# FFN gate/up projections of the odd chunks rewritten as seven half-size products, with new weight staging and a shared slot ring

A Trainium2 kernel in Tile, reviewed for correctness before it was run.

## The reference

~~~python
import math
import jax, jax.numpy as jnp
from jax import lax
import numpy as np
D_MODEL = 1024
BATCH = 1
SEQ = 256
DEPTH = 2
CHUNK = 64
Q_BLOCK = 128
ROPE_THETA = 500000.0
EPS = 1e-6
NEG_INF = -1e30
TINY = 1e-30
D_FF = 2816
MLA_HEADS = 4
MLA_NOPE = 128
MLA_ROPE = 64
MLA_V = 128
MLA_Q_RANK = 384
MLA_KV_RANK = 256
HG_HEADS = 4
HG_DK = 128
HG_DV = 128
DF_HEADS = 8
DF_DH = 64
DF_ROT = DF_DH // 4
N_EVEN = (DEPTH + 1) // 2
N_ODD = DEPTH // 2
EVEN_SPLITS = (MLA_Q_RANK, MLA_KV_RANK, MLA_ROPE, HG_HEADS * HG_DK, HG_HEADS * HG_DK, HG_HEADS * HG_DV, HG_HEADS * HG_DV)
EVEN_IN = sum(EVEN_SPLITS)
EVEN_MIX = MLA_HEADS * MLA_V + HG_HEADS * HG_DV
ODD_IN = 3 * DF_HEADS * 2 * DF_DH
ODD_MIX = DF_HEADS * 2 * DF_DH
kernel_name = 'hybrid_mla_hgrn2_diffattn_macaron'
def rms_norm(x, g):
    xf = x.astype(jnp.float32)
    y = xf * lax.rsqrt(jnp.mean(xf * xf, axis=-1, keepdims=True) + EPS)
    return (y * g.astype(jnp.float32)).astype(x.dtype)
def rope_tables(positions, dim):
    inv_freq = ROPE_THETA ** (-jnp.arange(0, dim, 2, dtype=jnp.float32) / dim)
    ang = positions.astype(jnp.float32)[..., None] * inv_freq
    return jnp.cos(ang), jnp.sin(ang)
def apply_rope(x, cos, sin):
    half = cos.shape[-1]
    shape = cos.shape[:2] + (1,) * (x.ndim - 3) + (half,)
    c = cos.reshape(shape)
    s = sin.reshape(shape)
    xf = x.astype(jnp.float32)
    x1, x2 = xf[..., :half], xf[..., half:]
    return jnp.concatenate([x1 * c - x2 * s, x2 * c + x1 * s], axis=-1).astype(x.dtype)
def partial_rope(x, cos, sin):
    rot = 2 * cos.shape[-1]
    return jnp.concatenate([apply_rope(x[..., :rot], cos, sin), x[..., rot:]], axis=-1)
def swiglu(x, w_gate, w_up, w_down):
    return (jax.nn.silu(x @ w_gate) * (x @ w_up)) @ w_down
def block_causal_mask(blk, seq):
    q_idx = blk * Q_BLOCK + jnp.arange(Q_BLOCK)
    k_idx = jnp.arange(seq)
    return (k_idx[None, :] // CHUNK) <= (q_idx[:, None] // CHUNK)
def to_query_blocks(t):
    b, s = t.shape[:2]
    return jnp.moveaxis(t.reshape((b, s // Q_BLOCK, Q_BLOCK) + t.shape[2:]), 1, 0)
def from_query_blocks(o):
    nb, b, qb = o.shape[:3]
    return jnp.moveaxis(o, 0, 1).reshape((b, nb * qb) + o.shape[3:])
def chunk_causal_attention(q, k, v, scale):
    seq = k.shape[1]
    def one_block(args):
        qb, blk = args
        s = jnp.einsum('bqhd,bkhd->bhqk', qb, k).astype(jnp.float32) * scale
        s = jnp.where(block_causal_mask(blk, seq), s, NEG_INF)
        p = jax.nn.softmax(s, axis=-1).astype(v.dtype)
        return jnp.einsum('bhqk,bkhd->bqhd', p, v)
    o = lax.map(one_block, (to_query_blocks(q), jnp.arange(seq // Q_BLOCK)))
    return from_query_blocks(o)
def chunk_causal_diff_attention(q, k, v, lam, scale):
    seq = k.shape[1]
    def one_block(args):
        qb, blk = args
        s = jnp.einsum('bqhcd,bkhcd->bchqk', qb, k).astype(jnp.float32) * scale
        s = jnp.where(block_causal_mask(blk, seq), s, NEG_INF)
        p = jax.nn.softmax(s, axis=-1)
        p = (p[:, 0] - lam * p[:, 1]).astype(v.dtype)
        return jnp.einsum('bhqk,bkhd->bqhd', p, v)
    o = lax.map(one_block, (to_query_blocks(q), jnp.arange(seq // Q_BLOCK)))
    return from_query_blocks(o)
def hgrn2_chunkwise(q, k, logf, v):
    b_, s_, h_, dk = q.shape
    dv = v.shape[-1]
    n = s_ // CHUNK
    def to_chunks(t):
        return jnp.moveaxis(t.reshape(b_, n, CHUNK, h_, t.shape[-1]), (1, 3), (0, 2))
    tril = jnp.tril(jnp.ones((CHUNK, CHUNK), dtype=bool))[:, :, None]
    def step(state, inp):
        qc, kc, gc, vc = inp
        bcum = jnp.cumsum(gc, axis=2)
        o_inter = jnp.einsum('bhtk,bhkv->bhtv', qc * jnp.exp(bcum), state)
        rel = bcum[:, :, :, None, :] - bcum[:, :, None, :, :]
        decay = jnp.where(tril, jnp.exp(jnp.where(tril, rel, 0.0)), 0.0)
        attn = jnp.einsum('bhtk,bhsk,bhtsk->bhts', qc, kc, decay)
        o_intra = jnp.einsum('bhts,bhsv->bhtv', attn, vc)
        b_last = bcum[:, :, -1:, :]
        k_dec = kc * jnp.exp(b_last - bcum)
        new_state = jnp.exp(b_last[:, :, 0, :])[..., None] * state + jnp.einsum('bhsk,bhsv->bhkv', k_dec, vc)
        return new_state, o_inter + o_intra
    init = jnp.zeros((b_, h_, dk, dv), jnp.float32)
    _, o = lax.scan(step, init, (to_chunks(q), to_chunks(k), to_chunks(logf), to_chunks(v)))
    return jnp.moveaxis(o, (0, 2), (1, 3)).reshape(b_, s_, h_, dv)
def even_mixer(h, cos_m, sin_m, w_in, g_q, w_uq, g_kv, w_ukv, lb, g_out, w_out):
    b_, s_, _ = h.shape
    z = h @ w_in
    idx = np.cumsum(EVEN_SPLITS)[:-1].tolist()
    c_q, c_kv, k_pe, hq, hf, hi, hg = jnp.split(z, idx, axis=-1)
    q = (rms_norm(c_q, g_q) @ w_uq).reshape(b_, s_, MLA_HEADS, MLA_NOPE + MLA_ROPE)
    q = jnp.concatenate([q[..., :MLA_NOPE], apply_rope(q[..., MLA_NOPE:], cos_m, sin_m)], axis=-1)
    kv = (rms_norm(c_kv, g_kv) @ w_ukv).reshape(b_, s_, MLA_HEADS, MLA_NOPE + MLA_V)
    k_nope, v = kv[..., :MLA_NOPE], kv[..., MLA_NOPE:]
    k_pe = apply_rope(k_pe.reshape(b_, s_, 1, MLA_ROPE), cos_m, sin_m)
    k = jnp.concatenate([k_nope, jnp.broadcast_to(k_pe, (b_, s_, MLA_HEADS, MLA_ROPE))], axis=-1)
    o_a = chunk_causal_attention(q, k, v, (MLA_NOPE + MLA_ROPE) ** -0.5)
    zf = hf.astype(jnp.float32).reshape(b_, s_, HG_HEADS, HG_DK)
    sig = jax.nn.sigmoid(zf)
    logf = jnp.log(jnp.maximum(lb + (1.0 - lb) * sig, TINY))
    kk = (1.0 - lb) * (1.0 - sig)
    qq = hq.astype(jnp.float32).reshape(b_, s_, HG_HEADS, HG_DK)
    vv = hi.astype(jnp.float32).reshape(b_, s_, HG_HEADS, HG_DV)
    o_b = hgrn2_chunkwise(qq, kk, logf, vv)
    gate = jax.nn.silu(hg.astype(jnp.float32).reshape(b_, s_, HG_HEADS, HG_DV))
    o_b = (rms_norm(o_b, g_out) * gate).astype(h.dtype)
    o = jnp.concatenate([o_a.reshape(b_, s_, -1), o_b.reshape(b_, s_, -1)], axis=-1)
    return o @ w_out
def odd_mixer(h, cos_d, sin_d, w_in, lam_p, g_head, w_out, lambda_init):
    b_, s_, _ = h.shape
    z = h @ w_in
    q, k, v = jnp.split(z, 3, axis=-1)
    q = partial_rope(q.reshape(b_, s_, DF_HEADS, 2, DF_DH), cos_d, sin_d)
    k = partial_rope(k.reshape(b_, s_, DF_HEADS, 2, DF_DH), cos_d, sin_d)
    v = v.reshape(b_, s_, DF_HEADS, 2 * DF_DH)
    lp = lam_p.astype(jnp.float32)
    lam = jnp.exp(jnp.sum(lp[0] * lp[1])) - jnp.exp(jnp.sum(lp[2] * lp[3])) + lambda_init
    o = chunk_causal_diff_attention(q, k, v, lam, DF_DH ** -0.5)
    o = rms_norm(o, g_head) * (1.0 - lambda_init)
    return o.reshape(b_, s_, -1) @ w_out
def setup_inputs(seed: int = 0) -> dict:
    key = jax.random.key(seed)
    ks = jax.random.split(key, 20)
    def nrm(k, shape, fan_in):
        return jax.random.normal(k, shape, jnp.float32) * fan_in ** -0.5
    def gain(k, shape):
        return 1.0 + 0.02 * jax.random.normal(k, shape, jnp.float32)
    x = jax.random.normal(ks[0], (BATCH, SEQ, D_MODEL), jnp.float32)
    offsets = jax.random.randint(ks[1], (BATCH, 1), 0, 64, dtype=jnp.int32) * CHUNK
    positions = (offsets + jnp.arange(SEQ, dtype=jnp.int32)[None, :]).astype(jnp.int32)
    return {
        'x': x,
        'positions': positions,
        'norm_g': gain(ks[2], (DEPTH, 3, 2, D_MODEL)),
        'ffn_w_gate': nrm(ks[3], (DEPTH, 2, D_MODEL, D_FF), D_MODEL),
        'ffn_w_up': nrm(ks[4], (DEPTH, 2, D_MODEL, D_FF), D_MODEL),
        'ffn_w_down': nrm(ks[5], (DEPTH, 2, D_FF, D_MODEL), D_FF),
        'ev_w_in': nrm(ks[6], (N_EVEN, D_MODEL, EVEN_IN), D_MODEL),
        'ev_g_q': gain(ks[7], (N_EVEN, MLA_Q_RANK)),
        'ev_w_uq': nrm(ks[8], (N_EVEN, MLA_Q_RANK, MLA_HEADS * (MLA_NOPE + MLA_ROPE)), MLA_Q_RANK),
        'ev_g_kv': gain(ks[9], (N_EVEN, MLA_KV_RANK)),
        'ev_w_ukv': nrm(ks[10], (N_EVEN, MLA_KV_RANK, MLA_HEADS * (MLA_NOPE + MLA_V)), MLA_KV_RANK),
        'ev_lb_logits': jax.random.normal(ks[11], (N_EVEN, HG_HEADS * HG_DK), jnp.float32),
        'ev_g_out': gain(ks[12], (N_EVEN, HG_HEADS, HG_DV)),
        'ev_w_out': nrm(ks[13], (N_EVEN, EVEN_MIX, D_MODEL), EVEN_MIX),
        'od_w_in': nrm(ks[14], (N_ODD, D_MODEL, ODD_IN), D_MODEL),
        'od_lambda': 0.1 * jax.random.normal(ks[15], (N_ODD, 4, DF_DH), jnp.float32),
        'od_g_head': gain(ks[16], (N_ODD, DF_HEADS, 2 * DF_DH)),
        'od_w_out': nrm(ks[17], (N_ODD, ODD_MIX, D_MODEL), ODD_MIX),
    }
def reference(x, positions, norm_g, ffn_w_gate, ffn_w_up, ffn_w_down, ev_w_in, ev_g_q, ev_w_uq, ev_g_kv, ev_w_ukv, ev_lb_logits, ev_g_out, ev_w_out, od_w_in, od_lambda, od_g_head, od_w_out):
    cos_m, sin_m = rope_tables(positions, MLA_ROPE)
    cos_d, sin_d = rope_tables(positions, DF_ROT)
    lb_w = jax.nn.softmax(ev_lb_logits.astype(jnp.float32), axis=0)
    lb_all = jnp.cumsum(lb_w, axis=0) - lb_w[0:1]
    for l in range(DEPTH):
        g = norm_g[l]
        h = swiglu(rms_norm(x, g[0, 0]), ffn_w_gate[l, 0], ffn_w_up[l, 0], ffn_w_down[l, 0])
        x = x + 0.5 * rms_norm(h, g[0, 1])
        h = rms_norm(x, g[1, 0])
        if l % 2 == 0:
            j = l // 2
            lb = lb_all[j].reshape(HG_HEADS, HG_DK)
            m = even_mixer(h, cos_m, sin_m, ev_w_in[j], ev_g_q[j], ev_w_uq[j], ev_g_kv[j], ev_w_ukv[j], lb, ev_g_out[j], ev_w_out[j])
        else:
            j = l // 2
            lambda_init = 0.8 - 0.6 * math.exp(-0.3 * l)
            m = odd_mixer(h, cos_d, sin_d, od_w_in[j], od_lambda[j], od_g_head[j], od_w_out[j], lambda_init)
        x = x + rms_norm(m, g[1, 1])
        h = swiglu(rms_norm(x, g[2, 0]), ffn_w_gate[l, 1], ffn_w_up[l, 1], ffn_w_down[l, 1])
        x = x + 0.5 * rms_norm(h, g[2, 1])
    return x
_drawn_inputs = setup_inputs
def setup_inputs(seed=0):
    import zlib
    import numpy as np
    out = dict(_drawn_inputs(seed))
    spreads = {}
    factors = {'ev_g_q': 8.0, 'ev_g_kv': 7.046, 'ev_g_out': 3.443, 'od_g_head': 5.406}
    for name, (base, spread) in spreads.items():
        noise = np.random.default_rng([zlib.crc32(name.encode()), seed]).standard_normal(out[name].shape)
        drawn = base * np.exp(spread * noise) if base else spread * noise
        out[name] = __import__('jax').numpy.asarray(drawn.astype(out[name].dtype))
    for name, factor in factors.items():
        out[name] = (out[name] * factor).astype(out[name].dtype)
    return out
~~~

## The kernel before

This version passed the check below.

Parts that the change does not touch are left out, as marked.

~~~python
import math
from contextlib import ExitStack
from fractions import Fraction
import numpy as np
import concourse.bass as bass
import concourse.tile as tile
from concourse import mybir
from concourse.masks import make_identity
from concourse._compat import with_exitstack
F32 = mybir.dt.float32
F32R = mybir.dt.float32r
I32 = mybir.dt.int32
AF = mybir.ActivationFunctionType
ALU = mybir.AluOpType
AX = mybir.AxisListType
PSUM = bass.MemoryType.PSUM
P = 128
D = 1024
KD = D // P
FF = 2816
NT = 2
S = NT * P
EPS = 1e-6
TINY = 1e-30
THETA = 500000.0
LI = 0.8 - 0.6 * math.exp(-0.3)
AHEAD_F = 6
WARM = 7
X1_AT = 2
FIRST_AT = (0, 1)
BUFS_F = 7
CHUNKS = [512, 512, 256, 512, 512, 512]
def _ffn_units(l, j):
    units = []
    c0 = 0
    starts = []
    for w in CHUNKS:
        starts.append((c0, w))
        c0 += w
    def down(ci):
        a, w = starts[ci]
        for f in range(a // P, (a + w) // P, 2):
            units.append(("ffn_w_down", (l, j), f, 2, [(0, D)]))
    for ci, (a, w) in enumerate(starts):
        step = 2048 // w
        for k in range(0, KD, step):
            units.append(("ffn_w_gate", (l, j), k, step, [(a, a + w)]))
        for k in range(0, KD, step):
            units.append(("ffn_w_up", (l, j), k, step, [(a, a + w)]))
        if ci > 0:
            down(ci - 1)
    down(len(CHUNKS) - 1)
    return units
EV_CQ = [(0, 384), (640, 704)]
EV_CKV = [(384, 640)]
EV_HQ = [(704, 1216)]
EV_HF = [(1216, 1728)]
EV_HI = [(1728, 2240)]
EV_HG = [(2240, 2752)]
def _even_units():
    u = []
    def grp(cols):
        n = sum(b - a for a, b in cols)
        step = 8 if n <= 256 else 4
        for k in range(0, KD, step):
            u.append(("ev_w_in", (0,), k, step, cols))
    grp(EV_CQ)
    grp(EV_CKV)
    grp(EV_HF)
    u.append(("ev_w_uq", (0,), 0, 3, [(192 * h, 192 * h + 128) for h in range(4)]))
    u.append(("ev_w_uq", (0,), 0, 3, [(192 * h + 128, 192 * h + 192) for h in range(4)]))
    u.append(("ev_w_ukv", (0,), 0, 2, [(256 * h, 256 * h + 128) for h in range(4)] + [(256 * h + 128, 256 * h + 256) for h in range(4)]))
    grp(EV_HQ)
    grp(EV_HI)
    grp(EV_HG)
    for k in range(0, KD, 2):
        u.append(("ev_w_out", (0,), k, 2, [(0, D)]))
    return u
def _odd_units():
    u = []
    for c0 in (0, 1024, 512, 1536, 2048, 2560):
        for k in range(0, KD, 4):
            u.append(("od_w_in", (0,), k, 4, [(c0, c0 + 512)]))
    for k in range(0, KD, 2):
        u.append(("od_w_out", (0,), k, 2, [(0, D)]))
    return u
BLOCKS = [_ffn_units(0, 0), _even_units(), _ffn_units(0, 1), _ffn_units(1, 0), _odd_units(), _ffn_units(1, 1)]
UNITS = [u for b in BLOCKS for u in b]
BLOCK_OF = [i for i, b in enumerate(BLOCKS) for _ in b]
MOVED = set()
for _i in range(1, len(UNITS)):
    if UNITS[_i - 1][0].endswith("w_out") and not UNITS[_i][0].endswith("w_out"):
        BLOCK_OF[_i - 1] = BLOCK_OF[_i]
        MOVED.add(_i - 1)
def _unit_width(u):
    return u[3] * sum(b - a for a, b in u[4])
def _pack(inputs):
    parts = []
    for name, idx, k0, nk, cols in UNITS:
        w = inputs[name][idx][k0 * P:(k0 + nk) * P]
        w = np.concatenate([w[:, a:b] for a, b in cols], axis=1) if len(cols) > 1 else w[:, cols[0][0]:cols[0][1]]
        parts.append(np.ascontiguousarray(w.reshape(nk, P, -1).transpose(1, 0, 2)).reshape(-1))
    return np.concatenate(parts)
def _hgrn_consts():
    j = np.arange(P)[:, None]
    t = np.arange(P)[None, :]
    w = np.zeros((P, 9, P), np.float32)
    mask = np.zeros((P, 8, P), np.int32)
# ... lines 109 to 123 left out
def _two_pi_parts(n):
    parts = []
    exact = Fraction("6.28318530717958647692528676655900576839433879875021164194988918461563")
    for _ in range(n):
        e = math.floor(math.log2(float(exact)))
        q = Fraction(2) ** (e - 7)
        v = (exact // q) * q
        parts.append(float(v))
        exact -= v
    return parts
@with_exitstack
def forward(ctx, tc, a):
    nc = tc.nc
    mm = nc.tensor.matmul
    const = ctx.enter_context(tc.tile_pool(name="const", bufs=1))
    wraw = ctx.enter_context(tc.tile_pool(name="wraw", bufs=5))
    wsp = ctx.enter_context(tc.tile_pool(name="wsp", bufs=5))
    xp = ctx.enter_context(tc.tile_pool(name="xp", bufs=1))
    gp = ctx.enter_context(tc.tile_pool(name="gp", bufs=2))
    cp = ctx.enter_context(tc.tile_pool(name="cp", bufs=3))
    sm = ctx.enter_context(tc.tile_pool(name="sm", bufs=24))
    psy = ctx.enter_context(tc.tile_pool(name="psy", bufs=4, space=PSUM))
    psw = ctx.enter_context(tc.tile_pool(name="psw", bufs=4, space=PSUM))
    def bank():
        return psw.tile([P, 512], F32, name="w", tag="w")
    def ybank():
        return psy.tile([P, 512], F32, name="y", tag="y")
    SPLIT = 1024
    state = {"i": 0, "off": 0, "block": -1, "pool": None, "first": None, "n": 0}
    queue = []
    los = []
    late = {}
    def emit_load():
        if state["i"] >= len(UNITS):
            return
        u = UNITS[state["i"]]
        pool, tag = (state["pool"], "f") if BLOCK_OF[state["i"]] == state["block"] else (wsp, "w")
        state["i"] += 1
        width = _unit_width(u)
        nk = u[3]
        off = state["off"]
        state["off"] += P * width
        src = a["w"][off:off + P * width].rearrange("(p n) -> p n", p=P)
        nc_ = width // nk
        per = max(1, SPLIT // nc_)
        for k in range(0, nk, per):
            n = min(per, nk - k)
            w = n * nc_
            raw = wraw.tile([P, SPLIT], F32, name="raw", tag="raw")
            moved = nc.sync.dma_start(raw[:, :w], src[:, k * nc_:k * nc_ + w])
            if state["n"] in late:
                after(late[state["n"]](), moved)
            hi = pool.tile([P, SPLIT], F32R, name="whi", tag=tag + "hi")
            lo = pool.tile([P, SPLIT], F32R, name="wlo", tag=tag + "lo")
            c = nc.scalar.copy(hi[:, :w], raw[:, :w])
            if state["first"] is not None:
                if 0 < state["n"] < 16:
                    after(c, state["first"])
            state["n"] += 1
            state["lo"] = nc.vector.tensor_tensor(lo[:, :w], raw[:, :w], hi[:, :w].bitcast(F32), op=ALU.subtract)
            if los:
                after(state["lo"], los[-1])
            los.append(state["lo"])
            queue.append((hi[:, :w].rearrange("p (k n) -> p k n", k=n), lo[:, :w].rearrange("p (k n) -> p k n", k=n), n, u[2] + k))
    def take(nk):
        got = []
        have = 0
        while have < nk:
            fill()
            s = queue.pop(0)
            got.append(s)
            have += s[2]
        assert have == nk, (have, nk)
        return got
    def mm3(ps, lhs, j, rhi, rlo, start, stop):
        hi, lo = lhs
        mm(ps, hi[:, j, :], rhi, start=start, stop=False)
        mm(ps, hi[:, j, :], rlo, start=False, stop=False)
        state["mm"] = mm(ps, lo[:, j, :], rhi, start=False, stop=stop)
    side = []
    def pump():
        if side:
            f = side.pop(0)
            if f is not None:
                f()
    def fill():
        ahead = 3 if state["pool"] is None else state["ahead"]
        while len(queue) < ahead + 1 and state["i"] < len(UNITS):
            if state["i"] in MOVED and BLOCK_OF[state["i"]] != state["block"]:
                break
            emit_load()
    def group(pss, lhss, n, nk=KD, k0=0):
        while k0 < nk:
            fill()
            hi, lo, m, _ = queue.pop(0)
            for ps, lhs in zip(pss, lhss):
                for i in range(m):
                    k = k0 + i
                    mm3(ps[:, :n], lhs, k, hi[:, i, :], lo[:, i, :], k == 0, k == nk - 1)
            k0 += m
            pump()
    def group_first(pa, pb, lhss, na, nb, turn1, after_a, at=None):
        subs = take(KD)
        if at is None:
            at = (len(subs) - 2,)
        k_of = [0]
        for sub in subs:
            k_of.append(k_of[-1] + sub[2])
        def part(t, ps, n, sub, k0):
            hi, lo, m, _ = sub
            o = ps[t][:, :n]
            xhi, xlo = lhss[t]
            for j, (lhs, rhs) in enumerate(((xhi, hi), (xlo, hi), (xhi, lo))):
                for i in range(m):
                    k = k0 + i
                    state["mm"] = mm(o, lhs[:, k, :], rhs[:, i, :], start=j == 0 and k == 0, stop=j == 2 and k == KD - 1)
        for si, sub in enumerate(subs):
            part(0, pa, na, sub, k_of[si])
            if si in at:
                turn1[at.index(si)]()
        after_a(0)
        fill()
        first_b = queue.pop(0)
        part(0, pb, nb, first_b, 0)
        if len(at) < 2:
            turn1[1]()
        for si, sub in enumerate(subs):
            part(1, pa, na, sub, k_of[si])
        after_a(1)
        part(1, pb, nb, first_b, 0)
        pump()
        group(pb, lhss, nb, k0=first_b[2])
    ident = const.tile([P, P], F32, name="ident")
    make_identity(nc, ident)
    mhalf = const.tile([P, 16], F32, name="mhalf")
    nc.gpsimd.memset(mhalf, -0.5)
    x = [xp.tile([P, D], F32, name=f"x{t}") for t in range(NT)]
    xT = [(xp.tile([P, KD, P], F32R, name=f"xThi{t}"), xp.tile([P, KD, P], F32R, name=f"xTlo{t}")) for t in range(NT)]
    oT = [(xp.tile([P, 4, P], F32R, name=f"oThi{t}"), xp.tile([P, 4, P], F32R, name=f"oTlo{t}")) for t in range(NT)]
    junk = xp.tile([P, D], mybir.dt.bfloat16, name="junk")
    def load_g(l, i, j, at=None):
        g = gp.tile([P, D], F32, name="g", tag="g")
        src = a["norm_g"][l, i, j:j + 1, :].broadcast_to([P, D])
        if at is None:
            nc.scalar.dma_start(g, src)
        else:
            late[at] = lambda: nc.sync.dma_start(g, src)
        return g
    def after(b, a_):
        tc.add_manual_dep(b.ins, a_.ins.name, mybir.DependencyInfo(mybir.DependencyClass.NoSync, mybir.DependencyReason.SCHED_ONLY), reason="order")
    def small(n=1):
        return sm.tile([P, 16], F32, name="sm", tag="sm")[:, :n]
    def rpow(ss, n, mul, add):
        v = small(n)
        nc.vector.tensor_scalar(v, ss, mul, add, op0=ALU.mult, op1=ALU.add)
        r = small(n)
        nc.gpsimd.tensor_tensor(r, v, mhalf[:, :n], op=ALU.pow)
        return r
    def to_T(src, dst, n, j0=0, bank=bank):
        hi, lo = dst
        for b in range(0, n, 4):
            w = min(4, n - b)
            ps = bank()
            for i in range(w):
                nc.tensor.transpose(ps[:, i * P:(i + 1) * P], src[:, (b + i) * P:(b + i + 1) * P], ident)
            done = split(ps[:, :w * P], hi[:, j0 + b:j0 + b + w, :], lo[:, j0 + b:j0 + b + w, :])
        return done
    def split(ps, hi, lo):
        h2 = hi.rearrange("p a b -> p (a b)")
        with tc.high_priority():
            c = nc.scalar.copy(h2, ps)
            return c, nc.vector.tensor_tensor(lo.rearrange("p a b -> p (a b)"), ps, h2.bitcast(F32), op=ALU.subtract)
    def turn_x(t, xg):
        def half(i):
            return lambda: to_T(xg[:, i * 512:(i + 1) * 512], xT[t], 4, 4 * i, ybank)
        return [half(0), half(1)]
    def rms_x(t, behind=None):
        ss = small()
        sq = nc.scalar.activation(junk, x[t], AF.Square, scale=1.0 / 32, accum_out=ss)
        if behind is not None:
            after(sq, behind)
        return rpow(ss, 1, 1.0, EPS)
    def post_norm(t, ys, g, half, gnext):
        with tc.high_priority():
            c = cp.tile([P, D], F32, name="c", tag="c")
            ss = small(2)
            for i in range(2):
                hs = slice(i * 512, (i + 1) * 512)
                nc.scalar.activation(junk[:, hs], ys[i], AF.Square, scale=(1.0 / 16 if half else 1.0 / 32), accum_out=ss[:, i:i + 1])
            v = small()
            nc.vector.tensor_tensor(c[:, :512], ys[0], g[:, :512], op=ALU.mult)
            nc.vector.tensor_scalar(v, ss[:, 0:1], ss[:, 1:2], (4 * EPS if half else EPS), op0=ALU.add, op1=ALU.add)
            r = small()
            nc.gpsimd.tensor_tensor(r, v, mhalf[:, :1], op=ALU.pow)
            nc.vector.tensor_tensor(c[:, 512:], ys[1], g[:, 512:], op=ALU.mult)
            xg = cp.tile([P, D], F32, name="xg", tag="c") if gnext is not None else None
            last = None
            for i in range(2):
                hs = slice(i * 512, (i + 1) * 512)
                upd = nc.vector.scalar_tensor_tensor(x[t][:, hs], c[:, hs], r, x[t][:, hs], op0=ALU.mult, op1=ALU.add)
                if last is not None:
                    after(upd, last)
                if gnext is None:
                    nc.sync.dma_start(a["out"][t * P:(t + 1) * P, hs], x[t][:, hs])
                else:
                    last = nc.vector.tensor_tensor(xg[:, hs], x[t][:, hs], gnext[:, hs], op=ALU.mult)
            return xg
    def finish(ys, gpost, half, gnext, pieces, at):
        xg = post_norm(0, ys[0], gpost, half, gnext)
        turns = turn_x(0, xg)
        for i, p in enumerate(pieces):
            if gnext is not None and i in at:
                turns[at.index(i)]()
            p()
        r0 = rms_x(0) if gnext is not None else None
        xg = post_norm(1, ys[1], gpost, half, gnext)
        if gnext is None:
            return None, None
        return [r0, rms_x(1)], turn_x(1, xg)
    def ffn_scope(block):
        fx = ExitStack()
        state["pool"] = fx.enter_context(tc.tile_pool(name="fw", bufs=BUFS_F))
        state["block"] = block
        state["ahead"] = AHEAD_F
        fp = fx.enter_context(tc.tile_pool(name="fp", bufs=2))
        fr = fx.enter_context(tc.tile_pool(name="fr", bufs=4))
        state["tmp"] = lambda: fp.tile([P, 512], F32, name="tmp", tag="h")
        return fx, fp, fr
    def ffn(scope, r, turn1, gpost, gnext, at=None):
        fx, fp, fr = scope
        with fx:
            nch = len(CHUNKS)
            h = [None] * NT
            hT = [None] * NT
            rn = [None] * NT
            def silu(t, ps, w):
                s = fp.tile([P, 512], F32, name="s", tag="s")
                nc.scalar.activation(s[:, :w], ps[:, :w], AF.Silu, scale=r[t])
                return s
            def gated(t, ps, s, w):
                hh = fp.tile([P, 512], F32, name="h", tag="h")
                nc.vector.scalar_tensor_tensor(hh[:, :w], ps[:, :w], r[t], s[:, :w], op0=ALU.mult, op1=ALU.mult)
                return hh
            def turn(t, w):
                hi = fr.tile([P, 4, P], F32R, name="hThi", tag="hThi")
                lo = fr.tile([P, 4, P], F32R, name="hTlo", tag="hTlo")
                to_T(h[t], (hi, lo), w // P)
                return hi, lo
            def down(t, subs, first, last, k0=0, banks=(0, 1)):
                for hi, lo, m, _ in subs:
                    for i in range(m):
                        k = k0 + i
                        for n in banks:
                            mm3(y[t][n], hT[t], k, hi[:, i, n * 512:(n + 1) * 512], lo[:, i, n * 512:(n + 1) * 512], k == first, k == last)
                    k0 += m
            w = CHUNKS[0]
            pg = [bank(), bank()]
            s = [None] * NT
            def after0(t):
                s[t] = silu(t, pg[t], w)
            pu = [bank(), bank()]
            group_first(pg, pu, xT, w, w, turn1, after0, at)
            y = [[ybank(), ybank()] for _ in range(NT)]
            h = [gated(t, pu[t], s[t], w) for t in range(NT)]
            for ci in range(1, nch):
                w, wp = CHUNKS[ci], CHUNKS[ci - 1]
                pg = [bank(), bank()]
                group(pg, xT, w)
                s = [silu(t, pg[t], w) for t in range(NT)]
                hT = [turn(t, wp) for t in range(NT)]
                pu = [bank(), bank()]
                group(pu, xT, w)
                h = [gated(t, pu[t], s[t], w) for t in range(NT)]
                if ci < nch - 1:
                    for k in range(wp // P):
                        sub = take(1)
                        for t in range(NT):
                            down(t, sub, 0 if ci == 1 else None, None, k)
            wp, wl = CHUNKS[-2] // P, CHUNKS[-1] // P
            hTp = hT
            subs = take(wp)
            hTl = [None] * NT
            down(0, subs[:wp - 1], None, None)
            hTl[0] = turn(0, CHUNKS[-1])
            down(0, subs[wp - 1:], None, None, wp - 1)
            down(1, subs[:1], None, None)
            hTl[1] = turn(1, CHUNKS[-1])
            down(1, subs[1:wp // 2], None, None, 1)
            subs2 = take(wl)
            hT = hTl
            down(0, subs2, None, wl - 1, banks=(0,))
            down(0, subs2, None, wl - 1, banks=(1,))
            def d1(hx, sub, k, banks, last=None):
                def go():
                    nonlocal hT
                    hT = hx
                    down(1, sub, None, last, k, banks)
                return go
            pieces = [d1(hTp, subs[i:i + 1], i, (0, 1)) for i in range(wp // 2, wp)]
            n0 = len(pieces) + wl
            for n in range(2):
                pieces += [d1(hTl, subs2[i:i + 1], i, (n,), wl - 1) for i in range(wl)]
            out = finish(y, gpost, True, gnext, pieces, [n0, n0 + wl // 2])
            state["pool"] = None
            return out
    def rope_tables(rt, cs, cd):
        r = rt.tile([P, NT, 40], F32, name="ang")
        ab = rt.tile([P, NT, 40], F32, name="ab")
        hp = rt.tile([P, 1], F32, name="hp")
        def angles():
            pos_i = rt.tile([P, NT], I32, name="pos_i")
            nc.scalar.dma_start(pos_i, a["positions"].rearrange("o (t p) -> p (o t)", p=P), allow_slow_non_contiguous=True)
            inv = rt.tile([P, 40], F32, name="inv")
            nc.scalar.dma_start(inv, a["inv"].broadcast_to([P, 40]))
            pos = rt.tile([P, NT], F32, name="pos")
            after(nc.vector.tensor_copy(pos, pos_i), state["lo"])
            for t in range(NT):
                nc.vector.tensor_scalar(r[:, t, :], inv, pos[:, t:t + 1], None, op0=ALU.mult)
            n = rt.tile([P, NT, 40], F32, name="n")
            magic = 1.5 * 2.0 ** 23
            for scale, cnt in ((2.0 ** 14, 7), (1.0, 5)):
                nc.vector.tensor_scalar(n, r, 1.0 / (2 * math.pi * scale), magic, op0=ALU.mult, op1=ALU.add)
                nc.vector.tensor_scalar(n, n, -magic, scale, op0=ALU.add, op1=ALU.mult)
                for c in _two_pi_parts(cnt):
                    nc.vector.scalar_tensor_tensor(r, n, -c, r, op0=ALU.mult, op1=ALU.add)
            lim = 3.1415925
            nc.vector.tensor_scalar(r, r, lim, -lim, op0=ALU.min, op1=ALU.max)
            nc.vector.scalar_tensor_tensor(ab, r, -1.0, r, op0=ALU.mult, op1=ALU.max)
            nc.vector.memset(hp, math.pi / 2)
        def tables():
            sn = rt.tile([P, NT, 40], F32, name="sn")
            cn = rt.tile([P, NT, 40], F32, name="cn")
            nc.scalar.activation(sn, r, AF.Sin)
            nc.scalar.activation(cn, ab, AF.Sin, scale=-1.0, bias=hp)
            for dst, o, w in ((cs, 0, 32), (cd, 32, 8)):
                for t in range(NT):
                    nc.vector.tensor_copy(dst[:, t, 0, 0:w], cn[:, t, o:o + w])
                    nc.vector.tensor_copy(dst[:, t, 0, w:2 * w], cn[:, t, o:o + w])
                    nc.vector.tensor_scalar(dst[:, t, 1, 0:w], sn[:, t, o:o + w], -1.0, None, op0=ALU.mult)
                    nc.vector.tensor_copy(dst[:, t, 1, w:2 * w], sn[:, t, o:o + w])
        return angles, tables
    def rope(v, tab, w, pool):
        n = v.shape[1]
        both = pool.tile([P, 512], F32, name="rp", tag="m")
# ... lines 468 to 473 left out
        nc.vector.tensor_tensor(t1, v, b(tab[:, 0, :]), op=ALU.mult)
        nc.vector.tensor_tensor(v, t1, t2, op=ALU.add)
    def mix_out():
        y = [[ybank(), ybank()] for _ in range(NT)]
        def part(t, subs, k0, n):
            for j, (hi, lo, m, _) in enumerate(subs):
                k = k0 + j
                mm3(y[t][n], oT[t] if k < 4 else xT[t], k % 4, hi[:, 0, n * 512:(n + 1) * 512], lo[:, 0, n * 512:(n + 1) * 512], k == 0, k == KD - 1)
        for k in range(2):
            sub = take(1)
            for t in range(NT):
                for n in range(2):
                    part(t, sub, k, n)
            pump()
        mid = take(2)
        for k in range(2):
            for n in range(2):
                part(0, mid[k:k + 1], 2 + k, n)
            pump()
        while side:
            pump()
        def second(gpost, gnext):
            subs = mid + take(4)
            part(0, subs[2:], 4, 0)
            part(0, subs[2:], 4, 1)
            pieces = [lambda n=n, i=i: part(1, subs[i:i + 1], 2 + i, n) for n in range(2) for i in range(6)]
            return finish(y, gpost, False, gnext, pieces, [8, 10])
        return second
    def even_prep(lb, lbm):
        def bounds():
            e0 = state["tmp"]()
            nc.scalar.dma_start(e0, a["ev_lb_logits"].broadcast_to([P, 512]))
            after(nc.vector.tensor_tensor(e0, e0, e0, op=ALU.subtract), state["lo"])
            nc.scalar.activation(e0, e0, AF.Exp)
            nc.vector.reciprocal(lbm, e0)
# ... lines 509 to 512 left out
    def even(r, turn1, tab, lb, lbm):
        with ExitStack() as ex:
            one = ex.enter_context(tc.tile_pool(name="e1", bufs=1))
            m = ex.enter_context(tc.tile_pool(name="em", bufs=5))
            mr = ex.enter_context(tc.tile_pool(name="emr", bufs=6))
            m2 = ex.enter_context(tc.tile_pool(name="em2", bufs=2))
            mask = one.tile([P, 8, P], I32, name="mask")
            nc.scalar.dma_start(mask, a["hmask"].rearrange("p (l t) -> p l t", l=8))
            W = one.tile([P, 9 * P], F32R, name="W")
            def load_sums():
                tmp = m2.tile([P, 2, 8, P], F32, name="E", tag="E").rearrange("p a l n -> p (a l n)")[:, :9 * P]
                nc.scalar.dma_start(tmp, a["hw"])
                nc.scalar.copy(W, tmp)
            gq = one.tile([P, 384], F32, name="gq")
            nc.scalar.dma_start(gq, a["ev_g_q"].broadcast_to([P, 384]))
            gkv = one.tile([P, 256], F32, name="gkv")
            nc.scalar.dma_start(gkv, a["ev_g_kv"].broadcast_to([P, 256]))
            gout = one.tile([P, 512], F32, name="gout")
            nc.scalar.dma_start(gout, a["ev_g_out"].rearrange("o h d -> o (h d)").broadcast_to([P, 512]))
            hsl = [slice(h * P, (h + 1) * P) for h in range(4)]
            def turn4(src, dst, rows=P, w=P, copy=None, bank=bank):
                pt = bank()
                for h in range(4):
                    nc.tensor.transpose(pt[0:rows, hsl[h]], src[:, h * w:(h + 1) * w], ident)
                (copy or nc.scalar.copy)(dst, pt[0:rows, :].rearrange("p (h n) -> p h n", h=4))
            kpeT = one.tile([64, S], F32, name="kpeT")
            cqT, ckvT, rq, rkv, cq, kp = [None] * NT, [None] * NT, [None] * NT, [None] * NT, [None] * NT, [None] * NT
            ps_cq = [bank(), bank()]
            def latent(t, ps, n, g, tag):
                ss = small()
                c = m.tile([P, 512], F32, name="m", tag="m")
# ... lines 544 to 546 left out
            def after_cq(t):
                cq[t], rq[t] = latent(t, ps_cq[t], 384, gq, "q")
                kp[t] = m2.tile([P, 1, 64], F32, name="kp", tag="kp")
                nc.scalar.activation(kp[t][:, 0, :], ps_cq[t][:, 384:448], AF.Copy, scale=r[t])
                rope(kp[t], tab[:, t], 32, m)
            def turn_cq(t):
                def go():
                    cqT[t] = (mr.tile([P, 4, P], F32R, name="cqThi", tag="mr"), mr.tile([P, 4, P], F32R, name="cqTlo", tag="mr"))
# ... lines 555 to 567 left out
            def turn_ckv(t):
                def go():
                    both = mr.tile([P, 4, P], F32R, name="ckT", tag="mr")
# ... lines 571 to 577 left out
            scratch = m2.tile([P, 2, 8, P], F32, name="E", tag="E").rearrange("p (t u) l n -> p t u (l n)", u=1)
            for t in range(NT):
                sig = scratch[:, t, 0, 0:512]
                nc.scalar.activation(sig, ps[t], AF.Sigmoid, scale=r[t])
                k_ = m2.tile([P, 512], F32, name="kk", tag="kk")
# ... lines 583 to 592 left out
            def log_f(t):
# ... lines 594 to 597 left out
                hi = mr.tile([P, 4, P], F32R, name="lfhi", tag="mr").rearrange("p h n -> p (h n)")
                lo = mr.tile([P, 4, P], F32R, name="lflo", tag="mr").rearrange("p h n -> p (h n)")
# ... lines 600 to 607 left out
            for t in range(NT):
                qn[t] = m.tile([P, 512], F32, name="m", tag="m")
                nc.scalar.activation(qn[t], psn[t], AF.Copy, scale=rq[t])
                qr[t] = m2.tile([P, 256], F32, name="qr", tag="qr")
                nc.scalar.activation(qr[t], psr[t][:, :256], AF.Copy, scale=rq[t])
                rope(qr[t].rearrange("p (h d) -> p h d", h=4), tab[:, t], 32, m)
            def turn_q(t):
                qT[t] = m2.tile([P, 4, P], F32, name="qT", tag="hqT")
                turn4(qn[t], qT[t], bank=ybank)
                qrT[t] = m2.tile([64, 4, P], F32, name="qrT", tag="qrT")
                turn4(qr[t], qrT[t], rows=64, w=64, bank=ybank)
            knT = one.tile([P, 4, S], F32, name="knT")
            va = [m2.tile([P, 512], F32, name=f"va{t}", tag="v") for t in range(NT)]
# ... lines 621 to 628 left out
            for t in range(NT):
                kn[t] = m.tile([P, 512], F32, name="m", tag="m")
# ... lines 631 to 636 left out
            def scores(t):
                nk = (t + 1) * P
                per = 512 // nk
                pm = one.tile([P, 4, nk], F32, name=f"pm{t}", tag=f"pm{t}")
# ... lines 641 to 657 left out
            def turn_p(t):
                for kt in range(t + 1):
# ... lines 660 to 662 left out
                    p_ = m.tile([P, 512], F32, name="m", tag="m")
# ... lines 664 to 671 left out
            XC = [one.tile([P, 4, P], F32, name="XC0"), None]
            A = [None] * NT
            def clear(t):
                A[t] = one.tile([P, 4, (t + 1) * P], F32, name=f"A{t}", tag=f"pm{t}")[:, :, 0:P]
# ... lines 676 to 678 left out
            def turn_hk(t):
                hkT[t] = m2.tile([P, 4, P], F32, name="hkT", tag="hkT")
                turn4(kk[t], hkT[t])
            def turn_hq(t):
                hqT[t] = m2.tile([P, 4, P], F32, name="hqT", tag="hqT")
                turn4(hq[t], hqT[t])
            def decays(t, hp):
                E = m2.tile([P, 2, 8, P], F32, name="E", tag="E")
# ... lines 687 to 695 left out
            def scaled(t, hp):
                E = Es[t, hp]
# ... lines 698 to 700 left out
                if XC[t] is None:
                    XC[t] = m.tile([P, 4, P], F32, name="XC1", tag="m")
# ... lines 703 to 713 left out
            def gram(t, hp):
                hs = slice(hp * 2, hp * 2 + 2)
                E = Es[t, hp]
# ... lines 717 to 730 left out
            def after_hq():
                for t in range(NT):
                    hq[t] = m.tile([P, 512], F32, name="m", tag="m")
# ... lines 734 to 746 left out
            vb = [m2.tile([P, 512], F32, name=f"vb{t}", tag="v") for t in range(NT)]
# ... lines 748 to 752 left out
            G = []
            for t in range(NT):
                g_ = m2.tile([P, 512], F32, name="G", tag="kk")
# ... lines 756 to 758 left out
            A01 = m.tile([P, 4, P], F32, name="A01", tag="m")
# ... lines 760 to 765 left out
            def out_b(t):
# ... lines 767 to 776 left out
                obs[t] = m.tile([P, 512], F32, name="m", tag="m")
# ... lines 778 to 783 left out
    def odd(r, turn1, tab):
        with ExitStack() as ex:
            one = ex.enter_context(tc.tile_pool(name="o1", bufs=1))
            m = ex.enter_context(tc.tile_pool(name="om", bufs=4))
            m2 = ex.enter_context(tc.tile_pool(name="om2", bufs=2))
            gh = one.tile([P, D], F32, name="gh")
            nc.scalar.dma_start(gh, a["od_g_head"].rearrange("o h d -> o (h d)").broadcast_to([P, D]))
            lp = m.tile([P, 4, 64], F32, name="lp", tag="lp", bufs=1)
            nc.scalar.dma_start(lp, a["od_lambda"].rearrange("o c d -> o (c d)").broadcast_to([P, 256]).rearrange("p (c d) -> p c d", c=4))
            pr = m.tile([P, 2, 64], F32, name="pr", tag="pr", bufs=1)
# ... lines 794 to 798 left out
            nlam = one.tile([P, 1], F32, name="nlam")
            nc.vector.tensor_tensor(nlam, e2[:, 1:2], e2[:, 0:1], op=ALU.subtract)
            nc.vector.tensor_scalar(nlam, nlam, -LI, None, op0=ALU.add)
            qT = [one.tile([P, 8, P], F32, name=f"qT{t}") for t in range(NT)]
            kT = one.tile([P, 8, S], F32, name="kT")
            v = [one.tile([P, D], F32, name=f"v{t}") for t in range(NT)]
# ... lines 805 to 807 left out
            def after_z(t, key, ps):
                z = m.tile([P, 512], F32, name="m", tag="m")
                nc.scalar.activation(z, ps, AF.Copy, scale=r[t])
                rope(z.rearrange("p (n d) -> p n d", d=64)[:, :, 0:16], tab[:, t], 8, m)
                zs[t, key] = z
            def turn_z(t, key):
                which, part = key
                pt = bank()
# ... lines 816 to 821 left out
            def scores(t, part, hl):
                nk = (t + 1) * P
                n = 512 // nk
                pm = m2.tile([P, 2, n, nk], F32, name="pm", tag="pm", bufs=3)
# ... lines 826 to 846 left out
            pTs = {(t, part): one.tile([P, t + 1, 4, P], F32, name=f"pT{t}{part}") for t in range(NT) for part in range(2)}
# ... lines 848 to 856 left out
            def attend(t, part):
                po = (ybank, bank)[part]()
                for hl in range(4):
                    h = part * 4 + hl
                    for kt in range(t + 1):
                        mm(po[:, hsl[hl]], pTs[t, part][:, kt, hl, :], v[kt][:, h * P:(h + 1) * P], start=kt == 0, stop=kt == t)
                ss = small(4)
                for h in range(4):
# ... lines 865 to 867 left out
                o_ = m.tile([P, 512], F32, name="m", tag="m")
# ... lines 869 to 872 left out
            def turn_o(t, part):
                to_T(obs[t, part], (oT, xT)[part][t], 4)
            def seq(*fs):
                def go():
# ... lines 877 to 882 left out
            side.extend([None, both(turn_z, (0, 0)), None, None])
            group_first(ps0, ps1, xT, 512, 512, turn1, lambda t: after_z(t, (0, 0), ps0[t]))
            plans = [
                [both(turn_z, (1, 0)), seq((scores, 0, 0, 0)), None, seq((scores, 1, 0, 0))],
                [seq((scores, 1, 0, 2), (turn_p, 0, 0, 0)), both(turn_z, (0, 1)), seq((turn_p, 1, 0, 0)), seq((turn_p, 1, 0, 2))],
                [both(turn_z, (1, 1)), seq((scores, 0, 1, 0)), None, seq((scores, 1, 1, 0))],
            ]
            for key, plan in zip([(1, 0), (0, 1), (1, 1)], plans):
                if key == (1, 0):
                    ps = ps1
                else:
                    ps = [bank(), bank()]
                    group(ps, xT, 512)
                for t in range(NT):
                    after_z(t, key, ps[t])
                side.extend(plan)
            for part in range(2):
                ps = [bank(), bank()]
                group(ps, xT, 512)
                for t in range(NT):
                    nc.scalar.activation(v[t][:, part * 512:(part + 1) * 512], ps[t], AF.Copy, scale=r[t])
# ... lines 904 to 907 left out
    g8 = cp.tile([P, D], F32, name="g8", tag="c")[0:KD, 0:P]
    nc.scalar.dma_start(g8, a["norm_g"][0, 0, 0, :].rearrange("(k p) -> k p", p=P))
    for i in range(2):
        nc.sync.dma_start(x[0][:, i * 512:(i + 1) * 512], a["x"][0, 0:P, i * 512:(i + 1) * 512])
    warm = ybank()
    for i in range(WARM):
        mm(warm[:, 0:P], ident, ident, start=True, stop=True)
    pg = bank()
    nc.tensor.transpose(pg[:, 0:KD], g8, ident[0:KD, 0:KD])
    gT = small(KD)
    nc.vector.tensor_copy(gT, pg[:, 0:KD])
    def turn_first(t):
        def half(i):
            def go():
                ps = ybank()
                for k in range(4):
                    turned = nc.tensor.transpose(ps[:, k * P:(k + 1) * P], x[t][:, (4 * i + k) * P:(4 * i + k + 1) * P], ident)
                    if t == 1 and k == 0:
                        after(turned, state["mm"])
                c = cp.tile([P, D], F32, name="c", tag="c")[:, 0:512]
                with tc.high_priority():
                    m = nc.vector.tensor_tensor(c.rearrange("p (k n) -> p k n", k=4), ps.rearrange("p (k n) -> p k n", k=4), gT[:, 4 * i:4 * i + 4].unsqueeze(2).broadcast_to([P, 4, P]), op=ALU.mult)
                if t == 1:
                    after(m, los[X1_AT])
                return split(c, xT[t][0][:, 4 * i:4 * i + 4, :], xT[t][1][:, 4 * i:4 * i + 4, :])
            return go
        return [half(0), half(1)]
    late[X1_AT] = lambda: nc.sync.dma_start(x[1], a["x"][0, P:2 * P, :])
    gpost, gnext = load_g(0, 0, 1, 20), load_g(0, 1, 0, 22)
    done = [f() for f in turn_first(0)]
    state["first"] = done[-1][0]
    fill()
    after(los[0], done[-1][1])
    turn1 = turn_first(1)
    r = [rms_x(0, state["first"]), rms_x(1, state["first"])]
    tabm = const.tile([P, NT, 2, 64], F32, name="ropem")
    tabd = const.tile([P, NT, 2, 16], F32, name="roped")
    with tc.tile_pool(name="pre", bufs=1) as pre:
        lb = pre.tile([P, 512], F32, name="lb")
        lbm = pre.tile([P, 512], F32, name="lbm")
        with tc.tile_pool(name="rt", bufs=1) as rt:
# ... lines 949 to 963 left out
_SMALL = ["x", "positions", "norm_g", "ev_g_q", "ev_g_kv", "ev_lb_logits", "ev_g_out", "od_lambda", "od_g_head"]
def kernel(**inputs):
    import concourse.bacc as _bacc
    import concourse.tile as _tile
    from concourse.bass_utils import run_bass_kernel_spmd as _run
    ins = {k: np.asarray(v) for k, v in inputs.items()}
    hw, hmask = _hgrn_consts()
    host = {k: np.ascontiguousarray(ins[k]) for k in _SMALL}
    host["w"] = _pack(ins)
    host["hw"] = hw
    host["hmask"] = hmask
    host["inv"] = _inv_freq().reshape(1, 40)
    nc = _bacc.Bacc("TRN2", target_bir_lowering=False, num_devices=1)
    arrays, aps = {}, {}
    for name, v in host.items():
        arrays[f"in_{name}_dram"] = v
        aps[name] = nc.dram_tensor(f"in_{name}_dram", v.shape, mybir.dt.from_np(v.dtype), kind="ExternalInput").ap()
    aps["out"] = nc.dram_tensor("out_0_dram", (S, D), F32, kind="ExternalOutput").ap()
    with _tile.TileContext(nc) as tc:
        forward(tc, aps)
    res = _run(nc, [arrays], core_ids=[0])
    return res.results[0]["out_0_dram"].reshape(1, S, D)
~~~

## The change

For chunks 1, 3 and 5 of each FFN, the gate and up projections of both row tiles are treated as one 2×2 block product and computed with seven half-K products instead of eight, in the Winograd arrangement. GpSimd forms the weight and activation sums. Raw weights stay in an eight-slot pool while they are combined in place, and partial results keep accumulating in PSUM between reads. Split weights rotate over nine slots drawn from two pools, and the DMA scratch is reduced to make room.

~~~diff
--- before.py
+++ after.py
@@ -27,10 +27,13 @@
 AHEAD_F = 6
 WARM = 7
 X1_AT = 2
 FIRST_AT = (0, 1)
-BUFS_F = 7
+BUFS_F = 4
 CHUNKS = [512, 512, 256, 512, 512, 512]
+SEVEN = (1,3,5)
+RAWS = 8
+RING = "wfwfwfwfw"
 def _ffn_units(l, j):
     units = []
     c0 = 0
     starts = []
@@ -42,8 +45,16 @@
         for f in range(a // P, (a + w) // P, 2):
             units.append(("ffn_w_down", (l, j), f, 2, [(0, D)]))
     for ci, (a, w) in enumerate(starts):
         step = 2048 // w
+        if ci in SEVEN:
+            gate, up = ([("ffn_w_" + n, (l, j), k, 4, [(a, a + w)]) for k in (0, 4)] for n in ("gate", "up"))
+            pa, pw = starts[ci - 1]
+            d = [("ffn_w_down", (l, j), f, 2, [(0, D)]) for f in range(pa // P, (pa + pw) // P, 2)]
+            half = (len(d) + 1) // 2 if ci < len(CHUNKS) - 1 else 0
+            units += [gate[0] + ("B11",), up[0] + ("T1",), up[1] + ("T2",), gate[1] + ("B21",), (None, None, 0, 4, [(a, a + w)], "T3")]
+            units += d[:half] + [(None, None, 0, 4, [(a, a + w)], "T4"), (None, None, 0, 4, [(a, a + w)], "B22")] + d[half:]
+            continue
         for k in range(0, KD, step):
             units.append(("ffn_w_gate", (l, j), k, step, [(a, a + w)]))
         for k in range(0, KD, step):
             units.append(("ffn_w_up", (l, j), k, step, [(a, a + w)]))
@@ -88,16 +99,18 @@
 UNITS = [u for b in BLOCKS for u in b]
 BLOCK_OF = [i for i, b in enumerate(BLOCKS) for _ in b]
 MOVED = set()
 for _i in range(1, len(UNITS)):
-    if UNITS[_i - 1][0].endswith("w_out") and not UNITS[_i][0].endswith("w_out"):
+    if (UNITS[_i - 1][0] or "").endswith("w_out") and not (UNITS[_i][0] or "").endswith("w_out"):
         BLOCK_OF[_i - 1] = BLOCK_OF[_i]
         MOVED.add(_i - 1)
 def _unit_width(u):
     return u[3] * sum(b - a for a, b in u[4])
 def _pack(inputs):
     parts = []
-    for name, idx, k0, nk, cols in UNITS:
+    for name, idx, k0, nk, cols, *_ in UNITS:
+        if name is None:
+            continue
         w = inputs[name][idx][k0 * P:(k0 + nk) * P]
         w = np.concatenate([w[:, a:b] for a, b in cols], axis=1) if len(cols) > 1 else w[:, cols[0][0]:cols[0][1]]
         parts.append(np.ascontiguousarray(w.reshape(nk, P, -1).transpose(1, 0, 2)).reshape(-1))
     return np.concatenate(parts)
@@ -148,32 +161,60 @@
         return psw.tile([P, 512], F32, name="w", tag="w")
     def ybank():
         return psy.tile([P, 512], F32, name="y", tag="y")
     SPLIT = 1024
-    state = {"i": 0, "off": 0, "block": -1, "pool": None, "first": None, "n": 0}
+    state = {"i": 0, "off": 0, "block": -1, "pool": None, "first": None, "n": 0, "turn": 0}
     queue = []
     los = []
     late = {}
+    kept = {}
     def emit_load():
         if state["i"] >= len(UNITS):
             return
         u = UNITS[state["i"]]
-        pool, tag = (state["pool"], "f") if BLOCK_OF[state["i"]] == state["block"] else (wsp, "w")
+        ours = BLOCK_OF[state["i"]] == state["block"]
         state["i"] += 1
         width = _unit_width(u)
         nk = u[3]
-        off = state["off"]
-        state["off"] += P * width
-        src = a["w"][off:off + P * width].rearrange("(p n) -> p n", p=P)
+        kind = u[5] if len(u) > 5 else None
+        if u[0] is not None:
+            off = state["off"]
+            state["off"] += P * width
+            src = a["w"][off:off + P * width].rearrange("(p n) -> p n", p=P)
         nc_ = width // nk
         per = max(1, SPLIT // nc_)
         for k in range(0, nk, per):
             n = min(per, nk - k)
             w = n * nc_
-            raw = wraw.tile([P, SPLIT], F32, name="raw", tag="raw")
-            moved = nc.sync.dma_start(raw[:, :w], src[:, k * nc_:k * nc_ + w])
-            if state["n"] in late:
-                after(late[state["n"]](), moved)
+            if u[0] is not None:
+                raw = (wraw if kind is None else state["raws"]).tile([P, SPLIT], F32, name="raw", tag="raw")
+                moved = nc.sync.dma_start(raw[:, :w], src[:, k * nc_:k * nc_ + w])
+                for key in [key for key in late if key <= state["n"]]:
+                    after(late.pop(key)(), moved)
+            if kind is not None:
+                sub = nc.gpsimd.tensor_tensor
+                if kind in ("B11", "B21"):
+                    kept[kind, k] = raw
+                elif kind == "T1":
+                    sub(raw, raw, kept["B11", k], op=ALU.subtract)
+                    kept["T", k] = raw
+                elif kind == "T2":
+                    kept["B22", k] = raw
+                    sub(kept["T", k], raw, kept["T", k], op=ALU.subtract)
+                    raw = kept["T", k]
+                elif kind == "T3":
+                    raw = kept["B11", k]
+                    sub(raw, kept["T", k], raw, op=ALU.subtract)
+                elif kind == "T4":
+                    raw = kept["B21", k]
+                    sub(raw, raw, kept["T", k], op=ALU.subtract)
+                else:
+                    raw = kept["B22", k]
+            pool, tag = wsp, "w"
+            if ours:
+                if RING[state["turn"] % len(RING)] == "f":
+                    pool, tag = state["pool"], "f"
+                state["turn"] += 1
             hi = pool.tile([P, SPLIT], F32R, name="whi", tag=tag + "hi")
             lo = pool.tile([P, SPLIT], F32R, name="wlo", tag=tag + "lo")
             c = nc.scalar.copy(hi[:, :w], raw[:, :w])
             if state["first"] is not None:
@@ -194,13 +235,13 @@
             got.append(s)
             have += s[2]
         assert have == nk, (have, nk)
         return got
-    def mm3(ps, lhs, j, rhi, rlo, start, stop):
+    def mm3(ps, lhs, j, rhi, rlo, start, stop, again=False):
         hi, lo = lhs
-        mm(ps, hi[:, j, :], rhi, start=start, stop=False)
-        mm(ps, hi[:, j, :], rlo, start=False, stop=False)
-        state["mm"] = mm(ps, lo[:, j, :], rhi, start=False, stop=stop)
+        mm(ps, hi[:, j, :], rhi, start=start, stop=False, skip_group_check=again)
+        mm(ps, hi[:, j, :], rlo, start=False, stop=False, skip_group_check=again)
+        state["mm"] = mm(ps, lo[:, j, :], rhi, start=False, stop=stop, skip_group_check=again)
     side = []
     def pump():
         if side:
             f = side.pop(0)
@@ -347,8 +388,10 @@
         state["ahead"] = AHEAD_F
         fp = fx.enter_context(tc.tile_pool(name="fp", bufs=2))
         fr = fx.enter_context(tc.tile_pool(name="fr", bufs=4))
         state["tmp"] = lambda: fp.tile([P, 512], F32, name="tmp", tag="h")
+        state["raws"] = fx.enter_context(tc.tile_pool(name="fraw", bufs=RAWS))
+        state["turn"] = 0
         return fx, fp, fr
     def ffn(scope, r, turn1, gpost, gnext, at=None):
         fx, fp, fr = scope
         with fx:
@@ -375,8 +418,79 @@
                         k = k0 + i
                         for n in banks:
                             mm3(y[t][n], hT[t], k, hi[:, i, n * 512:(n + 1) * 512], lo[:, i, n * 512:(n + 1) * 512], k == first, k == last)
                     k0 += m
+            def half(t, i):
+                return tuple(v[:, 4 * i:4 * i + 4, :] for v in xT[t])
+            def row_sums(fp):
+                xf = [cp.tile([P, D], F32, name="xf", tag="c") for _ in range(NT)]
+                A = [[xf[t][:, 512 * i:512 * i + 512] for i in range(2)] for t in range(NT)]
+                tt = nc.gpsimd.tensor_tensor
+                for t in range(NT):
+                    for i in range(2):
+                        hi, lo = (v.rearrange("p k n -> p (k n)").bitcast(F32) for v in half(t, i))
+                        tt(A[t][i], hi, lo, op=ALU.add)
+                tt(A[1][1], A[1][0], A[1][1], op=ALU.add)
+                tt(A[1][0], A[0][0], A[1][0], op=ALU.subtract)
+                tt(A[0][0], A[1][1], A[0][0], op=ALU.subtract)
+                tt(A[0][1], A[0][1], A[0][0], op=ALU.subtract)
+                more = [tuple(fp.tile([P, 4, P], F32R, name=f"S{n}{i}", bufs=1) for n in ("hi", "lo")) for i in range(2)]
+                out = []
+                for v, dst in zip((A[1][1], A[0][0], A[1][0], A[0][1]), (oT[0], oT[1], *more)):
+                    hi, lo = (d.rearrange("p k n -> p (k n)") for d in dst)
+                    nc.scalar.copy(hi, v)
+                    tt(lo, v, hi.bitcast(F32), op=ALU.subtract)
+                    out.append(dst)
+                return out
+            def prod(ps, lhs, start):
+                k0 = 0
+                while k0 < 4:
+                    fill()
+                    hi, lo, m, _ = queue.pop(0)
+                    for i in range(m):
+                        k = k0 + i
+                        mm3(ps, lhs, k, hi[:, i, :], lo[:, i, :], start and k == 0, k == 3, not start)
+                    k0 += m
+                    pump()
+            def seven(ci):
+                nonlocal h, hT
+                wp = CHUNKS[ci - 1] // P
+                kf = (wp // 2 + 1) // 2 * 2 if ci < nch - 1 else 0
+                wp = wp if ci < nch - 1 else 0
+                S1, S2, S3, S4 = sums
+                def held(ps):
+                    c = fp.tile([P, 512], F32, name="u", tag="u", bufs=2)
+                    nc.scalar.copy(c, ps)
+                    return c
+                def plus(c, ps):
+                    nc.vector.tensor_tensor(c, ps, c, op=ALU.add)
+                    return c
+                def downs(ks):
+                    for k in ks:
+                        sub = take(1)
+                        for t in range(NT):
+                            down(t, sub, 0 if ci == 1 else None, None, k)
+                X = bank()
+                prod(X, half(0, 0), True)
+                hT = [turn(0, CHUNKS[ci - 1]), None]
+                W = bank()
+                prod(W, S1, True)
+                p1 = held(X)
+                hT[1] = turn(1, CHUNKS[ci - 1])
+                prod(X, S2, False)
+                Y = bank()
+                prod(Y, half(0, 1), True)
+                u2 = held(X)
+                s0 = silu(0, plus(p1, Y), 512)
+                prod(X, S3, False)
+                downs(range(kf))
+                u3 = held(X)
+                c22 = plus(u3, W)
+                prod(X, half(1, 1), False)
+                s1 = silu(1, X, 512)
+                prod(W, S4, False)
+                h = [gated(0, plus(u2, W), s0, 512), gated(1, c22, s1, 512)]
+                downs(range(kf, wp))
             w = CHUNKS[0]
             pg = [bank(), bank()]
             s = [None] * NT
             def after0(t):
@@ -384,10 +498,14 @@
             pu = [bank(), bank()]
             group_first(pg, pu, xT, w, w, turn1, after0, at)
             y = [[ybank(), ybank()] for _ in range(NT)]
             h = [gated(t, pu[t], s[t], w) for t in range(NT)]
+            sums = row_sums(fp)
             for ci in range(1, nch):
                 w, wp = CHUNKS[ci], CHUNKS[ci - 1]
+                if ci in SEVEN:
+                    seven(ci)
+                    continue
                 pg = [bank(), bank()]
                 group(pg, xT, w)
                 s = [silu(t, pg[t], w) for t in range(NT)]
                 hT = [turn(t, wp) for t in range(NT)]
@@ -972,9 +1090,9 @@
     host["w"] = _pack(ins)
     host["hw"] = hw
     host["hmask"] = hmask
     host["inv"] = _inv_freq().reshape(1, 40)
-    nc = _bacc.Bacc("TRN2", target_bir_lowering=False, num_devices=1)
+    nc = _bacc.Bacc("TRN2", target_bir_lowering=False, num_devices=1, dynamic_dma_scratch_size=512)
     arrays, aps = {}, {}
     for name, v in host.items():
         arrays[f"in_{name}_dram"] = v
         aps[name] = nc.dram_tensor(f"in_{name}_dram", v.shape, mybir.dt.from_np(v.dtype), kind="ExternalInput").ap()
~~~

## The check

The check is the build for the chip, then a run in the instruction-level simulator with its race detector on. The run must end, and the outputs must be finite and agree with the reference within bounds. The ways it can end:

A. it passes
B. a data race: two accesses to the same memory (SBUF, PSUM or DRAM) that nothing orders, a PSUM bank conflict among them
C. a semaphore race: a wait that different increments can meet, or an increment or clear that is not ordered with a wait and can change what the wait sees
D. deadlock or hang: instructions wait on each other for ever, whether the build finds the cycle, the simulator stops, or the run times out
E. NaN or inf turns up in an output or on the way
F. wrong values: finite, but they differ from the reference by more than the check allows
G. a read of memory that was never written or still holds another tile's data, or an access out of bounds
H. the build refuses the kernel: no space, an operand or instruction that the hardware rules do not allow, or a check of the builder such as low-precision accumulation
I. the chip stops the program with an error

## The review, before the run

**Algebra.** The blocks are A = x by row tile and K half, B11 = gate low, B12 = up low, B21 = gate high, B22 = up high.
- `T1` gives B12−B11, `T2` gives B22−T1, and `T3` gives T2−B11 = B22−B12. `T4` gives B21−T2, the negated form, so it can be accumulated with plus.
- `row_sums` returns S1=A21+A22, S2=S1−A11, S3=A11−A21, S4=A12−S2, in the order that `seven` unpacks them.
- X runs P1, +P6, +P7, +A22·(B21−T2), which ends as C21. `p1+Y` is C11.
- `c22 = plus(u3, W)` reads W before `prod(W, S4, False)`, so it is U3+P5. `plus(u2, W)` reads W afterwards, so it is C12. All four are right.

**Unit order against consumption.** Each 4×512 unit yields two subs, and `prod` pops two.
- Chunk 1: `half`=1 unit, `kf`=2, then the remaining two downs.
- Chunk 3: the previous width is 256, so one unit, `kf`=2 and nothing after.
- Chunk 5: 0 before; the tail's `take(wp)` gets chunk 4's downs.
- `_pack` and `off` both skip `None` units.

**Raw tiles.** A seven-product chunk creates 2×4 = 8 tiles against `RAWS = 8`. All reuse comes before the next chunk's B11. The in-place `sub` calls follow the earlier hi/lo reads, and Tile orders these as WAR. Each sub is 2×512 = 1024 wide, so no unwritten tail is read. Chunk 0 has 8 subs and lookahead across a block end leaves at most 7, so no B11 is emitted with an old `state["raws"]`.

**PSUM.** X and W are whole-bank tiles, and their first product uses `start=True`. Later products use `start=False`, where the written bits are still set. The Trainium skill's PSUM page says that engine reads and writes do not change those bits and that a synchronised read of a partial sum is allowed. `held` and `plus` are ordered with the next matmul by Tile. Peak is X, W, Y plus one transpose bank, which is four of four. This relies on slots coming from a free pool.

**Split-weight slots.** `RING` has 5 w and 4 f, matching `wsp` 5 and `BUFS_F` 4. Tightest sets:
- `second()` holds six `w_out` subs: four in wsp, the moved pair one w and one f, so five wsp.
- `group_first` in block 0, or after another FFN, holds four gates plus `first_b`, all wsp: five.
- The FFN tail holds six consecutive ring subs, at most four w.

All fit, and the `los` chain follows the same order. At a pump the newest load is at most seven past the pop, so `e0` waiting on `state["lo"]` closes no cycle.

**Other buffers.** Tag `u` has two slots: `p1` is free after `s0`, before `u3` needs it. `oT` is idle during an FFN. `xf` uses two of the three `c` slots. The late loads at 20 and 22 fall on `T4`/`B22`, which have no DMA. The `key <= state["n"]` loop issues them at 24, before use.

**SBUF space, the least trusted place.** Bytes per partition:
- Permanent pools: 120128.
- FFN scope: 32768 + 20480 + 16384 + 32768 = 102400.
- `pre`: 4096. `rt`: about 1856 with 32-byte padding.

The total is 228480. The Trainium skill's SBUF page gives 224 KiB active with a 16 KiB DMA scratch by default. A scratch of 512 leaves at most 228864, which is at most 384 bytes spare; 1024 would not fit. All DMAs shown issue from sync or scalar, so the software descriptor ring is not needed.

**Numerics.** The sums are formed in fp32 and then split again into hi/lo with three passes. The largest intermediate has about twice the standard deviation of the result, so the error grows by a small factor from near fp32 level.

**Smaller doubts.** GpSimd writes an F32R output here, and `skip_group_check` is relied on to continue a closed group. Neither conflicts with anything visible.

A 0.82, B 0.02, C 0.01, D 0.05, E 0.01, F 0.03, G 0.01, H 0.04, I 0.01

Forecast: A

## The result

The version passed the check. It also gave the right result on a Trainium2 chip.

## Which parts matter

Each of these was run through the same check:

- the change without its part at lines 379 to 976 (from `w = CHUNKS[0]`) of the kernel before: was refused by the build ("AssertionError: (2, 1) /   line 1026, in kernel: forward(tc, aps) /   line 995, in forward: r, turn1 = ffn(ffn_scope(0), r, turn1, gpost, gnext, FIRST_AT)")

## Why

**Order of units and consumers.** The new unit list and the new consumer only work together, and the run with a part left out shows it for the new list with the old consumer. With that part removed (`seven` and its helpers, the loop test and the scratch argument), trip `ci = 1` runs the ordinary code over the new list. `group(pg, xT, w)` pops four subs of two k each (B11, T1). `group(pu, xT, w)` pops four more (T2, B21). `take(1)` then meets a T3 sub with `m = 2`, and `assert have == nk, (have, nk)` gives the reported `(2, 1)`.

With `seven` in place, the pops follow the list: B11, T1, T2, B21, T3, the first downs, T4, B22, the other downs. `half` counts units of two rows and `kf` counts rows. They agree: 1 and 2 at `ci = 1`, 1 and 2 at `ci = 3`, 0 and 0 at `ci = 5`.

**Algebra and moments of reading.** X holds P1, then P1+P6, then U3, then C21. `c22 = plus(u3, W)` stands before `prod(W, S4, False)`, so it adds only P5. `plus(u2, W)` stands after it, so it gets P5 and P3. If `c22` were taken after the second W product, row tile 1's up values would carry P3 as well: finite but wrong (not run). Tile keeps these reads and the later matmuls in code order.

**PSUM accumulation.** `start and k == 0` clears the bits once per bank. Later products go in with `start=False` onto columns that are already marked, so they add. Passing `start=True` to a later product would drop the earlier sum (not run). X, W, Y and one transpose bank fill the four `psw` slots. This needs slots to come from a free pool: in a strict rotation Y would be given X's slot while X is still live.

**Raw tiles.** Each rewritten chunk makes 2×4 = 8 raw tiles for `RAWS = 8`. The last readers of all eight (the T3, T4 and B22 splits and the T4 subtraction) come before the next such chunk's B11 in code order. The in-place subtractions overwrite a raw tile only after the earlier `hi`/`lo` reads of it, and Tile records that dependency.

**Late gain loads.** In block 0, chunk 0 takes counts 0–7. Chunk 1 takes B11 8–9, T1 10–11, T2 12–13, B21 14–15, T3 16–17, downs 18–19, T4 20–21, B22 22–23 and downs 24–25. The gain loads are keyed at 20 and 22, where nothing is transferred. `for key in [key for key in late if key <= state["n"]]` issues both at 24. The old exact test, kept under the DMA branch, would never have issued them, and `post_norm` would have read unwritten `g` tiles (not run).

**Space.** Permanent pools come to 120128 bytes per partition and the FFN scope to 102400, so 222528 before the small early pools. That already exceeds 224 KiB less a 16 KiB scratch (212992), so a scratch smaller than 16 KiB, here `dynamic_dma_scratch_size=512`, is needed by this count (not run). With `pre` and `rt` the sum is 228480 of at most 228864.

**Not settled.** The partial run stopped while `forward` was being traced, so it says nothing about space, slots or numerics. No run shows the margin to the error bound, the spare SBUF, or whether fewer raw or ring slots would hang.

## On a chip

The simulator models the written bits and the ordering, but a pass alone would leave open whether the silicon resumes an accumulation after VectorE and ScalarE have read the bank. The Trainium skill's PSUM page says the hardware allows a synchronised read in the middle of a group and that the stop flag has no observed effect. The reported chip result agrees, though only one is shown, with no error figure.

## The review in hindsight

The forecast was right. Two steps decided it. One traced X and W product by product and fixed where `c22` and `plus(u2, W)` read W. The other matched the order of units with the order of pops for chunks 1, 3 and 5. The partial run bears on the second, for chunk 1 alone: take the consumer away and the first `take(1)` meets a two-row sub.

The review also noticed that counts 20 and 22 now fall on units without a transfer, and closed that doubt with the changed `late` loop.

It named SBUF space as the least trusted place and worked it out to at most 384 bytes spare. The build accepted the kernel, which fits that sum, but no run prints the figure. The sum takes the 512 as bytes per partition, which the review did not flag as an inference.

## What to carry to other kernels

When a change reorders a work list, walk the producer and the consumer side by side for every distinct trip, in the same units. In the partial run the mismatch was refused by an assert in `take` that compares counts; by the code, `group` had already popped eight subs, six of them wrong, without complaint, so matching counts do not show that the order is right. Also check everything keyed on an old position in the list: a counter that now passes over entries without a transfer can silently skip an action. Where PSUM is read between accumulating products, fix for each read which products it must contain, and check that only the first matmul clears the bank's bits.
